# Expert feed-forward stage: placement of the scatter-add of one expert pair's output, and of the scatter-matrix transposes, relative to the next pair's down projection

A Trainium2 kernel in raw Bass, reviewed for correctness before it was run.

## The reference

~~~python
import math
import jax, jax.numpy as jnp
from jax import lax
import numpy as np
D_MODEL = 1024
BATCH = 1
SEQ = 512
DEPTH = 2
CHUNK = 64
N_MIXERS = 2
N_A = (DEPTH + 1) // 2
N_B = DEPTH // 2
D_RNN = D_MODEL
RG_BLOCKS = 4
RG_BW = D_RNN // RG_BLOCKS
CONV_W = 4
RG_C = 8.0
SB_HEADS = 16
SB_HEAD_DIM = D_MODEL // SB_HEADS
Q_BLOCK = 128
D_FF = int(math.ceil(8 * D_MODEL / 3 / 256) * 256)
RMS_EPS = 1e-6
def _rmsnorm(x, g):
    x32 = x.astype(jnp.float32)
    y = x32 * lax.rsqrt(jnp.mean(x32 * x32, axis=-1, keepdims=True) + RMS_EPS)
    return (y * g.astype(jnp.float32)).astype(x.dtype)
def _causal_depthwise_conv(x, w, b):
    c = x.shape[-1]
    y = lax.conv_general_dilated(
        x, w.astype(x.dtype)[:, None, :], window_strides=(1,),
        padding=[(CONV_W - 1, 0)], dimension_numbers=("NWC", "WIO", "NWC"),
        feature_group_count=c)
    return y + b.astype(x.dtype)
def _linear_scan(a, u):
    def combine(l, r):
        a_l, b_l = l
        a_r, b_r = r
        return a_l * a_r, a_r * b_l + b_r
    _, h = lax.associative_scan(combine, (a, u), axis=1)
    return h
def _rglru_mixer(h, w_in, conv_w, conv_b, w_r, b_r, w_i, b_i, lam, w_out):
    bsz, s, _ = h.shape
    proj = h @ w_in.astype(h.dtype)
    gate_br, x_br = proj[..., :D_RNN], proj[..., D_RNN:]
    gate = jax.nn.gelu(gate_br, approximate=True)
    xc = _causal_depthwise_conv(x_br, conv_w, conv_b)
    xg = xc.reshape(bsz, s, RG_BLOCKS, RG_BW).astype(jnp.float32)
    r = jax.nn.sigmoid(jnp.einsum("bsnc,ncd->bsnd", xg, w_r.astype(jnp.float32)).reshape(bsz, s, D_RNN)
                       + b_r.astype(jnp.float32))
    i = jax.nn.sigmoid(jnp.einsum("bsnc,ncd->bsnd", xg, w_i.astype(jnp.float32)).reshape(bsz, s, D_RNN)
                       + b_i.astype(jnp.float32))
    log_a = RG_C * r * jax.nn.log_sigmoid(lam.astype(jnp.float32))
    a = jnp.exp(log_a)
    mult = jnp.sqrt(jnp.maximum(-jnp.expm1(2.0 * log_a), 0.0))
    u = mult * (i * xc.astype(jnp.float32))
    hs = _linear_scan(a, u)
    y = (hs * gate.astype(jnp.float32)).astype(h.dtype)
    return y @ w_out.astype(h.dtype)
def _stick_breaking_attention(q, k, v):
    bsz, nh, s, dh = q.shape
    nq = s // Q_BLOCK
    scale = 1.0 / math.sqrt(dh)
    k32 = k.astype(jnp.float32)
    v32 = v.astype(jnp.float32)
    key_pos = jnp.arange(s)
    q_blocks = q.reshape(bsz, nh, nq, Q_BLOCK, dh).transpose(2, 0, 1, 3, 4)
    starts = jnp.arange(nq) * Q_BLOCK
    def block(args):
        qb, start = args
        z = jnp.einsum("bhqd,bhkd->bhqk", qb.astype(jnp.float32), k32) * scale
        q_pos = start + jnp.arange(Q_BLOCK)
        mask = key_pos[None, :] < q_pos[:, None]
        log_beta = jax.nn.log_sigmoid(z)
        log_1m = jnp.where(mask, jax.nn.log_sigmoid(-z), 0.0)
        suffix = lax.cumsum(log_1m, axis=3, reverse=True) - log_1m
        wts = jnp.where(mask, jnp.exp(log_beta + suffix), 0.0)
        return jnp.einsum("bhqk,bhkd->bhqd", wts, v32)
    out = lax.map(block, (q_blocks, starts))
    return out.transpose(1, 2, 0, 3, 4).reshape(bsz, nh, s, dh).astype(q.dtype)
def _sb_mixer(h, w_qkv, w_out):
    bsz, s, _ = h.shape
    qkv = (h @ w_qkv.astype(h.dtype)).reshape(bsz, s, 3, SB_HEADS, SB_HEAD_DIM)
    qkv = qkv.transpose(2, 0, 3, 1, 4)
    o = _stick_breaking_attention(qkv[0], qkv[1], qkv[2])
    o = o.transpose(0, 2, 1, 3).reshape(bsz, s, D_MODEL)
    return o @ w_out.astype(h.dtype)
def _swiglu(h, w_gate, w_up, w_down):
    g = h @ w_gate.astype(h.dtype)
    u = h @ w_up.astype(h.dtype)
    return (jax.nn.silu(g) * u) @ w_down.astype(h.dtype)
def first_inputs(seed: int = 0) -> dict:
    key = jax.random.key(seed)
    ks = jax.random.split(key, 20)
    f32 = jnp.float32
    def nrm(k, shape, fan_in):
        return jax.random.normal(k, shape, f32) * (fan_in ** -0.5)
    a0 = jax.random.uniform(ks[10], (N_A, D_RNN), f32, 0.9, 0.999)
    base = a0 ** (1.0 / RG_C)
    lam = jnp.log(base) - jnp.log1p(-base)
    return {
        "x": jax.random.normal(ks[0], (BATCH, SEQ, D_MODEL), f32),
        "norm_mix_g": 1.0 + 0.02 * jax.random.normal(ks[1], (DEPTH, D_MODEL), f32),
        "norm_ffn_g": 1.0 + 0.02 * jax.random.normal(ks[2], (DEPTH, D_MODEL), f32),
        "a_w_in": nrm(ks[3], (N_A, D_MODEL, 2 * D_RNN), D_MODEL),
        "a_conv_w": nrm(ks[4], (N_A, CONV_W, D_RNN), CONV_W),
        "a_conv_b": 0.01 * jax.random.normal(ks[5], (N_A, D_RNN), f32),
        "a_w_r": nrm(ks[6], (N_A, RG_BLOCKS, RG_BW, RG_BW), RG_BW),
        "a_b_r": 0.01 * jax.random.normal(ks[7], (N_A, D_RNN), f32),
        "a_w_i": nrm(ks[8], (N_A, RG_BLOCKS, RG_BW, RG_BW), RG_BW),
        "a_b_i": 0.01 * jax.random.normal(ks[9], (N_A, D_RNN), f32),
        "a_lambda": lam,
        "a_w_out": nrm(ks[11], (N_A, D_RNN, D_MODEL), D_RNN),
        "b_w_qkv": nrm(ks[12], (N_B, D_MODEL, 3 * D_MODEL), D_MODEL),
        "b_w_out": nrm(ks[13], (N_B, D_MODEL, D_MODEL), D_MODEL),
        "ffn_w_gate": nrm(ks[14], (DEPTH, D_MODEL, D_FF), D_MODEL),
        "ffn_w_up": nrm(ks[15], (DEPTH, D_MODEL, D_FF), D_MODEL),
        "ffn_w_down": nrm(ks[16], (DEPTH, D_FF, D_MODEL), D_FF),
        "final_g": 1.0 + 0.02 * jax.random.normal(ks[17], (D_MODEL,), f32),
    }
def first_block(x, norm_mix_g, norm_ffn_g, a_w_in, a_conv_w, a_conv_b, a_w_r, a_b_r,
              a_w_i, a_b_i, a_lambda, a_w_out, b_w_qkv, b_w_out,
              ffn_w_gate, ffn_w_up, ffn_w_down, final_g):
    for layer in range(DEPTH):
        h = _rmsnorm(x, norm_mix_g[layer])
        if layer % N_MIXERS == 0:
            j = layer // N_MIXERS
            mix = _rglru_mixer(h, a_w_in[j], a_conv_w[j], a_conv_b[j], a_w_r[j], a_b_r[j],
                               a_w_i[j], a_b_i[j], a_lambda[j], a_w_out[j])
        else:
            j = layer // N_MIXERS
            mix = _sb_mixer(h, b_w_qkv[j], b_w_out[j])
        x = x + mix
        h = _rmsnorm(x, norm_ffn_g[layer])
        x = x + _swiglu(h, ffn_w_gate[layer], ffn_w_up[layer], ffn_w_down[layer])
    return _rmsnorm(x, final_g)
DEPTH_2 = 1
GRID_W = 64
HEAD_DIM = 64
NA_HEADS = 8
NA_KH_MAX = 8
NA_KW = 16
NA_QBLK = 16
NA_BAND = 2 * NA_KW
NA_W = NA_HEADS * HEAD_DIM
GQA_HEADS = 8
GQA_KV_HEADS = 2
GQA_QBLK = 128
ROPE_THETA = 10000.0
GQA_Q_W = GQA_HEADS * HEAD_DIM
GQA_KV_W = GQA_KV_HEADS * HEAD_DIM
MEM_TOKENS = 256
MEM_HEADS = 4
MEM_HEAD_DIM = 128
MEM_W = MEM_HEADS * MEM_HEAD_DIM
N_BRANCH = 3
BRANCH_WIDTH = 512
GATE_W = N_BRANCH * D_MODEL
IN_W = 3 * NA_W + GQA_Q_W + 2 * GQA_KV_W + MEM_W + GATE_W
N_EXPERTS = 16
EC_CAPACITY_FACTOR = 2
D_FF_EXPERT = 1024
LN_EPS = 1e-5
DN_ALPHA = (2 * DEPTH_2) ** 0.25
DN_BETA = (8 * DEPTH_2) ** -0.25
NEG_INF = -1e30
def _split_points():
    sizes = (NA_W, NA_W, NA_W, GQA_Q_W, GQA_KV_W, GQA_KV_W, MEM_W)
    return tuple(int(v) for v in np.cumsum(sizes))
def layer_norm(x, g, b):
    xf = x.astype(jnp.float32)
    mu = jnp.mean(xf, axis=-1, keepdims=True)
    var = jnp.mean(jnp.square(xf - mu), axis=-1, keepdims=True)
    return ((xf - mu) * lax.rsqrt(var + LN_EPS) * g.astype(jnp.float32) + b.astype(jnp.float32)).astype(x.dtype)
def rms_norm(x, g):
    xf = x.astype(jnp.float32)
    ms = jnp.mean(jnp.square(xf), axis=-1, keepdims=True)
    return (xf * lax.rsqrt(ms + RMS_EPS) * g.astype(jnp.float32)).astype(x.dtype)
def axial_rope_tables(seq_len):
    t = jnp.arange(seq_len)
    row = (t // GRID_W).astype(jnp.float32)
    col = (t % GRID_W).astype(jnp.float32)
    half = HEAD_DIM // 2
    inv = ROPE_THETA ** (-jnp.arange(0, half, 2, dtype=jnp.float32) / half)
    ang = jnp.concatenate([row[:, None] * inv, col[:, None] * inv], axis=-1)
    return jnp.cos(ang), jnp.sin(ang)
def apply_rope(x, cos, sin):
    xf = x.astype(jnp.float32)
    x1, x2 = xf[..., 0::2], xf[..., 1::2]
    c, s = cos[None, :, None, :], sin[None, :, None, :]
    out = jnp.stack([x1 * c - x2 * s, x1 * s + x2 * c], axis=-1).reshape(x.shape)
    return out.astype(x.dtype)
def neighbourhood_attention(q, k, v, rpb):
    S, H, dh = q.shape
    rows = S // GRID_W
    kh = min(NA_KH_MAX, rows)
    ncb = GRID_W // NA_QBLK
    qg = q.reshape(rows, ncb, NA_QBLK, H, dh)
    kg = k.reshape(rows, GRID_W, H, dh)
    vg = v.reshape(rows, GRID_W, H, dh)
    r = jnp.arange(rows)
    row_start = jnp.clip(r - kh // 2, 0, rows - kh)
    key_rows = row_start[:, None] + jnp.arange(kh)
    cb = jnp.arange(ncb)
    band_start = jnp.clip(cb * NA_QBLK - NA_KW // 2, 0, GRID_W - NA_BAND)
    key_cols = band_start[:, None] + jnp.arange(NA_BAND)
    ri = key_rows[:, None, :, None]
    ci = key_cols[None, :, None, :]
    k_blk = kg[ri, ci]
    v_blk = vg[ri, ci]
    qcol = cb[:, None] * NA_QBLK + jnp.arange(NA_QBLK)
    col_start = jnp.clip(qcol - NA_KW // 2, 0, GRID_W - NA_KW)
    kc = key_cols[:, None, :]
    in_win = (kc >= col_start[:, :, None]) & (kc < col_start[:, :, None] + NA_KW)
    dr = key_rows - r[:, None]
    dc = jnp.clip(kc - qcol[:, :, None] + NA_KW - 1, 0, 2 * NA_KW - 2)
    bias = rpb[:, (dr + NA_KH_MAX - 1)[:, None, None, :, None], dc[None, :, :, None, :]]
    scores = jnp.einsum('rcqhd,rckwhd->hrcqkw', qg, k_blk,
                        preferred_element_type=jnp.float32) * (1.0 / math.sqrt(dh))
    scores = jnp.where(in_win[None, None, :, :, None, :], scores + bias.astype(jnp.float32), NEG_INF)
    p = jax.nn.softmax(scores, axis=(-2, -1))
    out = jnp.einsum('hrcqkw,rckwhd->rcqhd', p.astype(v.dtype), v_blk)
    return out.reshape(S, H * dh)
def gqa_attention(q, k, v, q_gain, k_gain, cos, sin):
    q = apply_rope(rms_norm(q, q_gain), cos, sin)
    k = apply_rope(rms_norm(k, k_gain), cos, sin)
    B, S, Hq, dh = q.shape
    hkv = k.shape[2]
    grp = Hq // hkv
    nblk = S // GQA_QBLK
    qb = q.reshape(B, nblk, GQA_QBLK, hkv, grp, dh).transpose(1, 0, 3, 4, 2, 5)
    scale = 1.0 / math.sqrt(dh)
    def block(qi):
        s = jnp.einsum('bkgqd,bskd->bkgqs', qi, k, preferred_element_type=jnp.float32) * scale
        p = jax.nn.softmax(s, axis=-1)
        return jnp.einsum('bkgqs,bskd->bqkgd', p.astype(v.dtype), v)
    out = lax.map(block, qb)
    return out.transpose(1, 0, 2, 3, 4, 5).reshape(B, S, Hq * dh)
def memory_attention(q, mk, mv):
    B, S, H, dm = q.shape
    s = jnp.einsum('bshd,bmhd->bhsm', q, mk, preferred_element_type=jnp.float32) * (1.0 / math.sqrt(dm))
    p = jax.nn.softmax(s, axis=-1)
    return jnp.einsum('bhsm,bmhd->bshd', p.astype(mv.dtype), mv).reshape(B, S, H * dm)
def expert_choice_ffn(x, w_router, w_gate_up, w_down):
    B, T, D = x.shape
    cap = EC_CAPACITY_FACTOR * T // N_EXPERTS
    logits = jnp.einsum('btd,de->bte', x, w_router, preferred_element_type=jnp.float32)
    aff = jax.nn.softmax(logits, axis=-1)
    gate, idx = lax.top_k(jnp.swapaxes(aff, 1, 2), cap)
    bidx = jnp.arange(B)[:, None, None]
    xs = x[bidx, idx]
    h = jnp.einsum('becd,edf->becf', xs, w_gate_up)
    hg, hu = jnp.split(h, 2, axis=-1)
    ye = jnp.einsum('becf,efd->becd', jax.nn.silu(hg) * hu, w_down)
    ye = ye * gate[..., None].astype(ye.dtype)
    return jnp.zeros_like(x).at[bidx, idx].add(ye)
def second_inputs(seed: int = 0) -> dict:
    key = jax.random.key(seed)
    ks = jax.random.split(key, 20)
    def nrm(k, shape, scale):
        return jax.random.normal(k, shape, jnp.float32) * scale
    return {
        "x": nrm(ks[0], (BATCH, SEQ, D_MODEL), 1.0),
        "mem": nrm(ks[1], (BATCH, MEM_TOKENS, D_MODEL), 1.0),
        "w_in": nrm(ks[2], (DEPTH_2, D_MODEL, IN_W), D_MODEL ** -0.5),
        "b_gate": nrm(ks[3], (DEPTH_2, GATE_W), 0.1),
        "na_rpb": nrm(ks[4], (DEPTH_2, NA_HEADS, 2 * NA_KH_MAX - 1, 2 * NA_KW - 1), 0.05),
        "gqa_q_gain": 1.0 + nrm(ks[5], (DEPTH_2, HEAD_DIM), 0.1),
        "gqa_k_gain": 1.0 + nrm(ks[6], (DEPTH_2, HEAD_DIM), 0.1),
        "w_mem_kv": nrm(ks[7], (DEPTH_2, D_MODEL, 2 * MEM_W), D_MODEL ** -0.5),
        "w_branch": nrm(ks[8], (DEPTH_2, N_BRANCH, BRANCH_WIDTH, D_MODEL), BRANCH_WIDTH ** -0.5),
        "w_out": nrm(ks[9], (DEPTH_2, D_MODEL, D_MODEL), D_MODEL ** -0.5 * DN_BETA),
        "ln1_g": 1.0 + nrm(ks[10], (DEPTH_2, D_MODEL), 0.1),
        "ln1_b": nrm(ks[11], (DEPTH_2, D_MODEL), 0.02),
        "w_router": nrm(ks[12], (DEPTH_2, D_MODEL, N_EXPERTS), D_MODEL ** -0.5),
        "w_gate_up": nrm(ks[13], (DEPTH_2, N_EXPERTS, D_MODEL, 2 * D_FF_EXPERT), D_MODEL ** -0.5),
        "w_down": nrm(ks[14], (DEPTH_2, N_EXPERTS, D_FF_EXPERT, D_MODEL), D_FF_EXPERT ** -0.5 * DN_BETA),
        "ln2_g": 1.0 + nrm(ks[15], (DEPTH_2, D_MODEL), 0.1),
        "ln2_b": nrm(ks[16], (DEPTH_2, D_MODEL), 0.02),
    }
def second_block(x, mem, w_in, b_gate, na_rpb, gqa_q_gain, gqa_k_gain, w_mem_kv, w_branch, w_out,
              ln1_g, ln1_b, w_router, w_gate_up, w_down, ln2_g, ln2_b):
    B, S, D = x.shape
    M = mem.shape[1]
    cos, sin = axial_rope_tables(S)
    for l in range(DEPTH_2):
        z = jnp.einsum('bsd,df->bsf', x, w_in[l])
        q_na, k_na, v_na, q_g, k_g, v_g, q_m, gate_logits = jnp.split(z, _split_points(), axis=-1)
        rpb = na_rpb[l]
        y_na = lax.map(lambda qkv: neighbourhood_attention(qkv[0], qkv[1], qkv[2], rpb),
                       (q_na.reshape(B, S, NA_HEADS, HEAD_DIM),
                        k_na.reshape(B, S, NA_HEADS, HEAD_DIM),
                        v_na.reshape(B, S, NA_HEADS, HEAD_DIM)))
        y_gqa = gqa_attention(q_g.reshape(B, S, GQA_HEADS, HEAD_DIM),
                              k_g.reshape(B, S, GQA_KV_HEADS, HEAD_DIM),
                              v_g.reshape(B, S, GQA_KV_HEADS, HEAD_DIM),
                              gqa_q_gain[l], gqa_k_gain[l], cos, sin)
        mkv = jnp.einsum('bmd,df->bmf', mem, w_mem_kv[l])
        mk, mv = jnp.split(mkv, 2, axis=-1)
        y_mem = memory_attention(q_m.reshape(B, S, MEM_HEADS, MEM_HEAD_DIM),
                                 mk.reshape(B, M, MEM_HEADS, MEM_HEAD_DIM),
                                 mv.reshape(B, M, MEM_HEADS, MEM_HEAD_DIM))
        branches = jnp.stack([y_na, y_gqa, y_mem], axis=2)
        proj = jnp.einsum('bsgk,gkd->bsgd', branches, w_branch[l])
        gates = jax.nn.sigmoid(gate_logits + b_gate[l]).reshape(B, S, N_BRANCH, D)
        merged = jnp.sum(gates * proj, axis=2)
        mix = jnp.einsum('bsd,de->bse', merged, w_out[l])
        x = layer_norm(DN_ALPHA * x + mix, ln1_g[l], ln1_b[l])
        ffn = expert_choice_ffn(x, w_router[l], w_gate_up[l], w_down[l])
        x = layer_norm(DN_ALPHA * x + ffn, ln2_g[l], ln2_b[l])
    return x
def setup_inputs(seed=0):
    out = dict(first_inputs(seed))
    for name, value in second_inputs(seed + 1).items():
        if name != "x":
            out[name + "_2"] = value
    return out
def reference(
    x, norm_mix_g, norm_ffn_g, a_w_in, a_conv_w, a_conv_b, a_w_r, a_b_r, a_w_i, a_b_i, a_lambda,
    a_w_out, b_w_qkv, b_w_out, ffn_w_gate, ffn_w_up, ffn_w_down, final_g, mem_2, w_in_2,
    b_gate_2, na_rpb_2, gqa_q_gain_2, gqa_k_gain_2, w_mem_kv_2, w_branch_2, w_out_2, ln1_g_2,
    ln1_b_2, w_router_2, w_gate_up_2, w_down_2, ln2_g_2, ln2_b_2,
):
    x = first_block(
        x, norm_mix_g, norm_ffn_g, a_w_in, a_conv_w, a_conv_b, a_w_r, a_b_r, a_w_i, a_b_i,
        a_lambda, a_w_out, b_w_qkv, b_w_out, ffn_w_gate, ffn_w_up, ffn_w_down, final_g,
    )
    return second_block(
        x, mem_2, w_in_2, b_gate_2, na_rpb_2, gqa_q_gain_2, gqa_k_gain_2, w_mem_kv_2,
        w_branch_2, w_out_2, ln1_g_2, ln1_b_2, w_router_2, w_gate_up_2, w_down_2, ln2_g_2,
        ln2_b_2,
    )
_drawn_inputs = setup_inputs
def setup_inputs(seed=0):
    import zlib
    import numpy as np
    out = dict(_drawn_inputs(seed))
    spreads = {}
    factors = {'norm_mix_g': 2.92,
     'a_b_r': 8.0,
     'a_b_i': 8.0,
     'b_gate_2': 8.0,
     'na_rpb_2': 29.273,
     'gqa_q_gain_2': 8.0,
     'gqa_k_gain_2': 8.0,
     'ln2_b_2': 2.75}
    for name, (base, spread) in spreads.items():
        noise = np.random.default_rng([zlib.crc32(name.encode()), seed]).standard_normal(out[name].shape)
        drawn = base * np.exp(spread * noise) if base else spread * noise
        out[name] = __import__('jax').numpy.asarray(drawn.astype(out[name].dtype))
    for name, factor in factors.items():
        out[name] = (out[name] * factor).astype(out[name].dtype)
    return out
~~~

## The kernel before

This version passed the check below.

Parts that the change does not touch are left out, as marked.

~~~python
import math
from collections import namedtuple
from contextlib import ExitStack
import numpy as np
import concourse.bass as bass
from concourse import mybir
F = mybir.dt.float32
R = mybir.dt.float32r
B16 = mybir.dt.bfloat16
ALU = mybir.AluOpType
ACT = mybir.ActivationFunctionType
AX = mybir.AxisListType
T = 512
D = 1024
DC = 8
FF = 2816
FH = 11
ALPHA = 2.0 ** 0.25
RMS_EPS = 1e-6
LN_EPS = 1e-5
NRAW = 6
NLATE = 4
NSPL = 3
AHEAD = 2
NE = 16
CAP = 64
NEARLY = 10
NRING = 16
SPARE = ((4, 23), (0, 39), (1, 39))
NBACK = 4
NGATE = 5
NWARM = 21
VEC = {}
# ... lines 34 to 39 left out
NVEC = _at
CST = {}
# ... lines 42 to 46 left out
NCST = _at
NORMS = (("gmix", 0), ("gffn", 0), ("gmix", 8), ("gffn", 8), ("gfin", 0))
OFF = (0, 512, 1024, 896)
WID = (512, 384, 256, 128)
BAND = (0, 8, 24, 32)
# ... lines 52 to 553 left out
        return {"n": 4, "there": lambda: f"q{c}" in there, "score": score, "turn": turn}
    def na_pair(c):
        def project():
            for i, name in enumerate(("nq", "nk", "nv")):
                def done(name=name):
                    o.add(name, c)
                    o.release((name, c), "scaled", name, c)
                yield from o.lin_steps((name, c), [("w2", (4 * i + c,), 8)], "h", done, size=2)
                if i == 1 and c == 0:
                    o.add("na_bias", 0)
                    o.add("na_mask", 0, 0)
            yield
            if c == 0:
                yield
            for j in range(2):
                natural(("nvn", c, j))
            there.add(("na", c))
        def score(u, k):
            for y in range(2):
                o.claim("ns", c, u, y)
            o.add("na_score", c, u)
            for y in range(2):
                o.release(("ns", c, u, y), "masked", "ns", c, u, y)
        def turn(u, k):
            o.claim("nt", c, u)
            o.add("na_turn", c, u)
            o.release(("nt", c, u), "turn", "nt", c, u)
            if c < 3:
                o.add("na_mask", c + 1, u)
            if (c, u) == (0, 3):
                o.add("na_bias", 3)
            def values():
                if u == 0:
                    claim_out("no", c)
                o.add("na_values", c, u)
                if u == 3:
                    release_out(("no", c), "lo", "b", c)
            return values
        return {"n": 4, "there": lambda: ("na", c) in there, "score": score, "turn": turn, "qkv": project}
    na_pairs = [na_pair(c) for c in range(4)]
    def gqa_work():
        br = branches(2, 2)
        for c in range(1, 4):
            q = rope(f"q{c}", 12 + c, 2)
            for w in "qqqqbbqbbqbb" if c == 1 else "qqqqbbqbbqbbbb":
                step(q if w == "q" else br)
                yield
        yield from br
        yield from na_pairs[0]["qkv"]()
    def na_work():
        br = branches(1, 2)
        for c in range(1, 4):
            q = na_pairs[c]["qkv"]()
            for w in "qqqqqqqqqqqqbbbbqqbbbbbbbb":
                step(q if w == "q" else br)
                yield
        yield from br
        for d in range(2):
            yield from gate(0, d, 2)
    staged([gqa_pair(c) for c in range(4)], gqa_work(), [4, 3], 1, last_values)
    o.add("na_bias", 1)
    for u in range(1, 4):
        o.add("na_mask", 0, u)
    o.add("na_bias", 2)
    staged(na_pairs, na_work(), [5], 1)
    for b in (6, 7):
        o.freed[b] = obank[b]
    o.only(*range(8))
    for d in range(DC):
        o.add("final_x", d)
        finish(branch(0, d))
        o.add("merged", d)
    for tb in range(4):
        for h in range(2):
            o.claim("mix", tb, h)
    o.add("residual")
    us = []
    for k in range(DC):
        us.append(o.unit("w2o", (slice(None), slice(None), k), 8))
        o.add("split", us[k] + AHEAD)
        if k < 5:
            o.add("mix", k, us[k], range(4))
    return us
def experts_order(o, us):
    def block(tb, *between):
        for k in range(5, DC):
            o.add("mix", k, us[k], (tb,))
            for f, a in between:
                if a == k:
                    f()
        for h in range(2):
            o.add("stat", 0, tb, h)
        o.add("norm", 0, tb)
        for h in range(2):
            o.release(("mix", tb, h), *(("lnx", "x", 0, tb), ("ln", "x", 0, tb))[h])
    def turned(tb):
        def run():
            for h in range(2):
                o.claim("xt", tb, h)
            o.add("x_turn", tb)
            o.release(("xt", tb, 0), "xnat", tb)
            o.release(("xt", tb, 1), "route", "xt", tb)
        return run
    o.add("upto")
    block(0)
    block(1)
    turned(0)()
    o.claim("lg", 0)
    block(2, (turned(1), 7))
    block(3, (turned(2), 6))
    for tb in range(3):
        o.add("logits", tb)
    for part in range(4):
        o.claim("xt", 3, part)
    o.add("x_turn", 3)
    for part in range(4):
        o.release(("xt", 3, part), *(("xnat", "xt3", part) if part < 2 else ("route", "xt3", part)))
    o.add("evict_lg", 0, 3)
    o.release(("lg", 0), "xnat", "lt")
    o.claim("lg", 3)
    o.add("logits", 3)
    o.add("evict_lg", 3, 4)
    o.release(("lg", 3), "route", "lt")
    o.claim("lgt")
    o.add("turn_lg", 0, 3)
    o.add("turn_lg", 3, 4)
    o.claim("warm")
    o.add("affinity")
    o.add("xh_last")
    o.release(("lgt",), "route", "sub")
    o.claim("aft")
    o.add("turn_af")
    o.add("warm", 0, 30)
    o.add("topk")
    o.release(("aft",), "route", "out", 0)
    o.claim("least")
    o.add("least")
    o.claim("pos")
    o.add("warm", 1, 2)
    o.add("places")
    o.add("warm", 2, 5)
    o.release(("warm",), "ex", "warm", 2)
    o.release(("least",), "route", "chosen")
    o.release(("pos",), "route", "pq")
    def gather(q, d):
        o.claim("ga", q, d)
        o.add("gather", q, d)
        o.release(("ga", q, d), "xs", q, d)
    def scatter(i, *tbs):
        for tb in tbs:
            for h in range(2):
                o.claim("sc", i, tb, h)
                o.add("scatter", i, tb, h)
                o.release(("sc", i, tb, h), "xup", "sc", i, tb, h)
    def back(c):
        if c == 0:
            o.add("ident")
        if c:
            o.claim("xb", c - 1)
            o.add("back_turn", c - 1)
            o.release(("xb", c - 1), "xup", "back", c - 1)
        if c < DC:
            o.claim("xr", c)
            o.add("back", c)
            o.release(("xr", c), "back", c)
    def carry(tb, *halves):
        for h in halves:
            o.claim("fin", tb, h)
            o.add("carry", tb, h)
    for i in range(8):
        q = i // 2
        for n in range(4):
            o.claim("h", i, n)
        if i == 0:
            o.add("one_hot", 0)
            gather(0, 0)
            gather(0, 1)
        for k in range(8):
            o.add("up", i, k)
            if i % 2 and i < 7 and k % 2:
                gather(q + 1, k - 1)
                gather(q + 1, k)
            if i == 0 and k % 2 and k < 7:
                gather(0, k + 1)
                gather(0, k + 2)
            if i == 7 and 1 <= k < 5:
                scatter(6, k - 1)
                o.add("halves", k - 1)
            elif i == 7 and k >= 5 and k < 7:
                carry(k - 5, 0, 1)
            elif i == NBACK:
                back(k)
        if i == NBACK:
            back(DC)
        for n in range(2):
            o.add("silu", i, n)
            o.release(("h", i, n), "silu", i, n)
            o.release(("h", i, 2 + n), "mul", i, n)
        if i == 0:
            o.add("alpha")
        elif i < 7:
            scatter(i - 1, *range(4))
        for half in range(2):
            o.claim("ht", i, half)
            o.add("h_turn", i, half)
            o.release(("ht", i, half), "turn", "ht", i, half)
            if i % 2 == 0 and half == 0:
                o.claim("gw", q)
                o.add("slot_gates", q)
                o.release(("gw", q), "xs", "gw", q)
        for n in range(2):
            o.claim("y", i, n)
        def y_out(n):
            o.add("y_out", i, n)
            o.release(("y", i, n), "lo", "y2", i, n)
        if i == 7:
            break
        for k in range(4):
            o.add("down", i, k)
            if i % 2 == 0 and k == 0:
                for j in range(2):
                    o.claim("gt", "e", q, j)
                    o.add("scatter_t", q, j)
                    o.release(("gt", "e", q, j), "turn", "gt", q, j)
                if q < 3:
                    o.add("one_hot", q + 1)
        y_out(0)
        y_out(1)
    def scattered(h, *tbs):
        for tb in tbs:
            o.add("scatter", 7, tb, h)
    o.add("down", 7, 0)
    o.add("down", 7, 1)
    carry(2, 0, 1)
    o.add("down_half", 0, 0)
    o.add("down_half", 0, 1)
    y_out(0)
    o.add("down_half", 1, 0)
    scattered(0, 0, 1, 2)
    for tb in range(3):
        o.add("stat", 1, tb, 0)
    o.add("down_half", 1, 1)
    carry(3, 0)
    scattered(0, 3)
    y_out(1)
    o.add("stat", 1, 3, 0)
    scattered(1, 0, 1, 2)
    carry(3, 1)
    scattered(1, 3)
    def normed(tb):
        o.add("norm", 1, tb)
        o.release(("fin", tb, 0), "lnx", "x", 1, tb)
        if tb % 2 == 0:
            o.release(("fin", tb, 1), "lnx", "x", 1, tb, 1)
        for c in (0, 2):
            if tb % 2 == 0:
                o.claim("ot", tb // 2, c)
            o.add("out_turn", tb, c)
    def right(tb):
        o.add("norm_right", tb)
        o.release(("fin", tb, 1), "ln", "x", 1, tb)
        for c in (4, 6):
            o.claim("ot", tb // 2, c)
            o.add("out_turn", tb - 1, c)
            o.add("out_turn", tb, c)
    for tb in range(4):
        o.add("stat", 1, tb, 1)
        if tb:
            normed(tb - 1)
    right(1)
    normed(3)
    right(3)
    for half in range(2):
        for c in range(0, DC, 2):
            o.add("out", half, c)
def whole_order():
    o = Order()
    rglru_order(o)
    ffn_order(o, 0, 2)
    sb_order(o)
    ffn_order(o, 1, 4)
    us = mixer2_order(o)
    o.n_dense = len(o.units)
    experts_order(o, us)
    return o
def program(nc, I, OUT, plan, stop=None):
    o = whole_order()
    S = {}
    with ExitStack() as ctx:
        def sb(name, shape, dt=F, cx=None):
            return (cx or ctx).enter_context(nc.sbuf_tensor(name, shape, dt))
        def signal(name, step=1):
            S[name] = Signal(ctx.enter_context(nc.semaphore("s_" + name)), plan[name] if plan is not None else None, step)
            return S[name]
        PS = ctx.enter_context(nc.psum_tensor("PS", [128, 8, 512], F))
        X = sb("X", [128, DC, T])
        V = sb("V", [128, NVEC])
        C = sb("C", [128, NCST])
        LC = sb("LC", [128, 16])
        WRT = sb("WRT", [128, DC, NE])
        AF = sb("AF", [128, 4 * NE])
        PO = sb("PO", [128, 4 * NE])
        SM = sb("SM", [128, 16])
        PICK = sb("PICK", [128, 16])
        LV = sb("LV", [128, 1])
        dense = ExitStack()
        RS = sb("RS", [128, T], F, dense)
        ST = sb("ST", [128, T], F, dense)
        SQ = sb("SQ", [128, 2, T], F, dense)
        SA = sb("SA", [128, T], F, dense)
        HH = sb("HH", [128, DC, T], R, dense)
        HL = sb("HL", [128, DC, T], R, dense)
        RAW = [sb(f"RAW{i}", [128, 1024], F, dense) for i in range(NLATE)]
        pa = ExitStack()
        RAW += [sb(f"RAW{i}", [128, 1024], F, pa) for i in range(NLATE, NRAW)]
        pa.close()
        XT = sb("XT", [128, 2, 4, 256], F, dense)
        WH = [sb(f"WH{i}", [128, 1024], R, dense) for i in range(NSPL)]
        WL = [sb(f"WL{i}", [128, 1024], R, dense) for i in range(NSPL)]
        GX = sb("GX", [128, 2, T], F, dense)
        ph = ExitStack()
        pa = ExitStack()
        S0 = sb("S0", [128, DC, T], F, pa)
        pa.close()
        YH = sb("YH", [128, DC, T], R, ph)
        YL = sb("YL", [128, DC, T], R, ph)
        XB = [sb(f"XB{i}", [128, T + 4], F, ph) for i in range(2)]
        XC = [sb(f"XC{i}", [128, T], F, ph) for i in range(4)]
        XCH = [sb(f"XCH{i}", [128, T], R, ph) for i in range(4)]
        XCL = [sb(f"XCL{i}", [128, T], R, ph) for i in range(4)]
        GG = [sb(f"GG{i}", [128, T], F, ph) for i in range(2)]
        RI = [sb(f"RI{i}", [128, 2, T], F, ph) for i in range(2)]
        pa = ExitStack()
        ON = sb("ON", [128, 128], F, pa)
        WM = sb("WM", [128, T], R, pa)
        pa.close()
        TA = [sb(f"TA{i}", [128, 3, T], F, ph) for i in range(2)]
        ph.close()
        MH, ML, G1, S1, U1 = [None] * 2, [None] * 2, [None] * 2, [None] * 2, [None] * 2
        for l in range(2):
            ph = ExitStack()
            MH[l] = sb(f"MH{l}", [128, FH, T], R, ph)
            ML[l] = sb(f"ML{l}", [128, FH, T], R, ph)
            G1[l] = sb(f"G1{l}", [128, 2, T], F, ph)
            S1[l] = sb(f"S1{l}", [128, 2, T], F, ph)
            U1[l] = sb(f"U1{l}", [128, 2, T], F, ph)
            ph.close()
        ph = ExitStack()
        OH = sb("OH", [128, DC, T], R, ph)
        OL = sb("OL", [128, DC, T], R, ph)
        QK = [sb(f"QK{i}", [128, 3, T], F, ph) for i in range(2)]
        VN = [sb(f"VN{i}", [128, T], F, ph) for i in range(2)]
        ZP = [sb(f"ZP{i}", [128, 1280], F, ph) for i in range(2)]
        WT = [sb(f"WT{i}", [128, 1280], F, ph) for i in range(2)]
        IB = sb("IB", [128, 256], B16, ph)
        ph.close()
        ph = ExitStack()
        YP = [sb(f"YP{i}", [128, 2, 4, T], R, ph) for i in range(2)]
        ACC = sb("ACC", [128, DC, T], F, ph)
        HB = sb("HB", [128, 24], F, ph)
        pa = ExitStack()
        pk = ExitStack()
        AT = sb("AT", [128, 4, T], F, pk)
        pk.close()
        VZ = sb("VZ", [128, 2, T], F, pa)
        KS = sb("KS", [128, 2, T], R, pa)
        pm = ExitStack()
        MKV = sb("MKV", [128, 4, 2, 256], F, pm)
        QM = sb("QM", [128, 2, T], F, pm)
        PM = [sb(f"PM{i}", [128, 256], F, pm) for i in range(3)]
        PT = [sb(f"PT{i}", [128, 2, T], F, pm) for i in range(2)]
        pm.close()
        pg = ExitStack()
        GT2 = [sb("GT2", [128, 2, 4, 256], F, pg), XT]
        PG = [sb(f"PG{i}", [128, T], F, pg) for i in range(4)]
        pg.close()
        pn = ExitStack()
        BM = [None] * 4
        NV, BI = [None] * 2, [None] * 2
        for i in (1, 2, 3):
            BM[i] = sb(f"BM{i}", [128, 2, 256], F, pn)
        NV[1] = sb("NV1", [128, 1024], F, pn)
        BI[1] = sb("BI1", [128, 2, 384], F, pn)
        sb("gqa_end", [128, 768], F, pn)
        NB = sb("NB", [128, 4, 256], F, pn)
        NV[0] = sb("NV0", [128, 1024], F, pn)
        BM[0] = sb("BM0", [128, 2, 256], F, pn)
        BI[0] = sb("BI0", [128, 2, 384], F, pn)
        pn.close()
        pa.close()
        GH = sb("GH", [128, DC, T], R, ph)
        GL = sb("GL", [128, DC, T], R, ph)
        ph.close()
        dense.close()
        px = ExitStack()
        pa = ExitStack()
        XF = sb("XF", [128, 4, D], F, pa)
        pa.close()
        XL = sb("XL", [128, 4, D], R, px)
        early = [sb(f"SL{i}", [128, 2048], F, px) for i in range(3)]
        XH = sb("XH", [128, 4, D], R, px)
        pa = ExitStack()
        WK = sb("WK", [64, 256], F, pa)
        UT = sb("UT", [128, 256], R, pa)
        CH = sb("CH", [128, 8 * NE], R, pa)
        PQ = sb("PQ", [128, 8 * NE], F, pa)
        LT = sb("LT", [128, T], F, pa)
        AP2 = sb("AP2", [128, 2, 2, 32], F, pa)
        T8 = sb("T8", [64, CAP + 1], F, pa)
        TB = sb("TB", [NE, CAP + 1], F, pa)
        TH = sb("TH", [NE, 1], F, pa)
        pa.close()
        XS = sb("XS", [128, DC, 256], F, px)
        PE = sb("PE", [128, 4, 256], R, px)
        HG = [sb("HG", [128, 512], F, px)[:, :], C[:, CST["ones"] + 2048:CST["ones"] + 2560]]
        HT = [t.rearrange("p (c n) -> p c n", n=128) for t in HG]
        late = [sb(f"SL{i}", [128, 2048], F, px) for i in (15, 10, 11)]
        early += [sb(f"SL{i}", [128, 2048], F, px) for i in range(3, 9)]
        early += [C[:, CST["ones"]:CST["ones"] + 2048]]
        late += [sb(f"SL{i}", [128, 2048], F, px) for i in (12, 13, 14)]
        x_slots = [X[:, 4 * i:4 * i + 4, :].rearrange("p c t -> p (c t)") for i in range(2)]
        pa = ExitStack()
        once = [sb("SL16", [128, 2048], F, pa)]
        pa.close()
        YOH = sb("YOH", [128, D], R, px)
        YOL = sb("YOL", [128, D], R, px)
        GT = [sb(f"GT{i}", [128, T], R, px) for i in range(2)]
        SL = early + late + once + x_slots
        assert CST["ones"] + 2560 == NCST and len(early) == NEARLY and len(SL) == NRING + len(SPARE)
        BN = sb("BN", [128, 4, 2, 6], F, px)
        MV = sb("MV", [128, 4, 2], F, px)
        SD = sb("SD", [128, 3, 4], F, px)
        GA = sb("GA", [128, 8], F, px)
        IR = sb("IR", [128, 128], R, px)
# ... lines 988 to 1007 left out
        MF = AT[:, :, :].rearrange("p a (b n) -> p (a b) n", n=256)
        MMH = YP[1][:, 0, :, :].rearrange("p a (b n) -> p (a b) n", n=256)
        MML = YP[1][:, 1, :, :].rearrange("p a (b n) -> p (a b) n", n=256)
        NQ = [AT[:, 2 - 2 * i:4 - 2 * i, :] for i in range(2)]
        VG, Z = VZ[:, 0, :], VZ[:, 1, :]
        VC = GX[:, 0, :]
        FLOOR = PO[:, 0:8]
        RQ = {f"q{c}": AF[:, 8 * (c % 2):8 * (c % 2) + 8] for c in range(4)}
        ROPE = {"k": (KS[:, 0, :], KS[:, 1, :])}
        for c in range(4):
            ROPE[f"q{c}"] = YP[1][:, 0, c, :], YP[1][:, 1, c, :]
        BEFORE = {"q0": "k", "q1": "q0", "q2": "q1", "q3": "q2"}
        NT = [t[:, :].rearrange("p (j n) -> p j n", n=128) for t in (ST, SA)]
# ... lines 1021 to 1198 left out
        def act_program(e):
            for c in range(DC):
                e.dma_start(X[:, c, :], I["x"][:, c, :]).then_inc(*d_x[c].did())
            for kind, *a in o.steps:
# ... lines 1203 to 1315 left out
                elif kind == "gate2":
                    g, d = a
                    G = ACC[:, d, :] if g == 2 else GX[:, d % 2, :]
# ... lines 1319 to 1532 left out
        def dve_program(e):
            for kind, *a in o.steps:
# ... lines 1535 to 1710 left out
                elif kind == "gate2":
                    g, d = a
                    G = ACC[:, d, :] if g == 2 else GX[:, d % 2, :]
# ... lines 1714 to 1718 left out
                elif kind == "branch":
                    g, d = a
                    G = ACC[:, d, :] if g == 2 else GX[:, d % 2, :]
# ... lines 1722 to 1778 left out
                elif kind == "gqa_score":
# ... lines 1780 to 1795 left out
                    for y in range(2):
                        P = PG[2 * (u % 2) + y][:, :]
# ... lines 1798 to 1975 left out
                elif kind == "back_turn":
                    c, = a
                    e.wait_ge(*tr("xb", c))
                    e.tensor_tensor(X[:, c, :], X[:, c, :], bank("xb", c), ALU.add).then_inc(*xup.did("back", c))
                elif kind == "scatter" and a[0] < 7:
                    i, tb, h = a
                    y, new = rows(tb, h), bank("sc", i, tb, h).rearrange("p (c t) -> p c t", c=4)
# ... lines 1983 to 2065 left out
        def pe_program(e):
            for kind, *a in o.steps:
# ... lines 2068 to 2472 left out
                elif kind == "down_half":
# ... lines 2474 to 2481 left out
                    if x:
                        m.then_inc(*ex.did("y", 7, n))
                elif kind == "scatter":
                    i, tb, h = a
                    if tb == 0:
# ... lines 2487 to 2537 left out
def _consts():
# ... lines 2539 to 2566 left out
    put("iota", np.tile(np.arange(1, 65, dtype=np.float32), (128, 1)))
# ... lines 2568 to 2629 left out
def _build(nc, arrays, plan, stop=None):
    aps = {n: nc.dram_tensor(f"in_{n}_dram", a.shape, mybir.dt.from_np(a.dtype), kind="ExternalInput").ap()
           for n, a in arrays.items()}
    out = nc.dram_tensor("out_dram", (DC, 128, T), F, kind="ExternalOutput").ap()
# ... lines 2634 to 2645 left out
~~~

## The change

The scatter of pair i-1 used to run as one block of eight PSUM results between the SiLU of pair i and the turn of its hidden state. The change spreads it over the down projection of pair i: token block 0 after `down` k=0, block 1 after k=1, blocks 2 and 3 after k=2. The turn can then start earlier, and vector-engine evictions overlap dense matmuls. The transposes that rebuild `GT` for the next four experts, and the next `one_hot`, move from k=0 to k=3 so that they still follow the scatter. Pair 0 has nothing to scatter and keeps them at k=0.

~~~diff
--- before.py
+++ after.py
@@ -750,10 +750,8 @@
             o.release(("h", i, n), "silu", i, n)
             o.release(("h", i, 2 + n), "mul", i, n)
         if i == 0:
             o.add("alpha")
-        elif i < 7:
-            scatter(i - 1, *range(4))
         for half in range(2):
             o.claim("ht", i, half)
             o.add("h_turn", i, half)
             o.release(("ht", i, half), "turn", "ht", i, half)
@@ -769,15 +767,17 @@
         if i == 7:
             break
         for k in range(4):
             o.add("down", i, k)
-            if i % 2 == 0 and k == 0:
+            if i % 2 == 0 and k == (3 if i else 0):
                 for j in range(2):
                     o.claim("gt", "e", q, j)
                     o.add("scatter_t", q, j)
                     o.release(("gt", "e", q, j), "turn", "gt", q, j)
                 if q < 3:
                     o.add("one_hot", q + 1)
+            if 0 < i < 7 and k < 3:
+                scatter(i - 1, *((0,), (1,), (2, 3))[k])
         y_out(0)
         y_out(1)
     def scattered(h, *tbs):
         for tb in tbs:
~~~

## The check

The check is the build for the chip, then a run in the instruction-level simulator with its race detector on. The run must end, and the outputs must be finite and agree with the reference within bounds. The ways it can end:

A. it passes
B. a data race: two accesses to the same memory (SBUF, PSUM or DRAM) that nothing orders, a PSUM bank conflict among them
C. a semaphore race: a wait that different increments can meet, or an increment or clear that is not ordered with a wait and can change what the wait sees
D. deadlock or hang: instructions wait on each other for ever, whether the build finds the cycle, the simulator stops, or the run times out
E. NaN or inf turns up in an output or on the way
F. wrong values: finite, but they differ from the reference by more than the check allows
G. a read of memory that was never written or still holds another tile's data, or an access out of bounds
H. the build refuses the kernel: no space, an operand or instruction that the hardware rules do not allow, or a check of the builder such as low-precision accumulation
I. the chip stops the program with an error

## The review, before the run

PE, ACT, DVE and Pool walk the same `o.steps`, so the change only permutes steps. The question is which dependency relied on the old permutation. Several wait lines are not shown. They are judged from the visible claims and releases, and from the old order having passed.

**Coverage.** The old branch ran `scatter(i - 1, *range(4))` for i=1..6. The new guard is `0 < i < 7 and k < 3` with `((0,), (1,), (2, 3))[k]`. Each i still emits blocks 0, 1, 2, 3 once each, with h inner. i=7 breaks before this loop and keeps its own `scatter(6, k - 1)`. Count and order within a scatter are unchanged, so the PE branch `if tb == 0:` still comes first.

**GT, two buffers.** This is the real hazard. At even i, `scatter(i-1)` reads the odd half of the previous q, and `scatter_t(q, 0..1)` causes both halves to be rewritten. Leaving `scatter_t` at k=0 would destroy `GT[1]` under blocks 1 to 3. With `k == (3 if i else 0)` the transposes follow every scatter matmul on PE. The eviction needs the transposed bank, and PE matmuls complete in program order (the Trainium skill, "TensorE: Matmul & The Clock Gate"). The next reader is `scatter(i)` in `down(i+1)`, or in `up(7)` for i=6. Both come after the `turn` eviction in step order.

**YOH/YOL, one buffer.** `y_out(i)` overwrites what `scatter(i-1)` reads. The last scatter is after k=2, and `down(i,3)` then closes the y banks. A wait on finished y therefore still covers the scatter reads. Putting a scatter at k=3 would have broken this; none is there. The alias with `SL16` is unaffected: unit 23 belongs to i=0 (24 units per pair).

**X.** The spare weight slots in X end at unit 39, the last `up` unit of i=1. `scatter(0)` now runs in `down(1)`, later than before. Each scatter stays inside its own i, so the order against `back` at i=4 holds: 0..2 before, 3 after. At i=4, `h_turn` now separates `back_turn` from `scatter(3)`. It depends on `mul`, which DVE runs after `back_turn`, so ordering is tighter. Between `scatter(i-1)` and `scatter(i)`, DVE does `y_out(i)`, whose `lo` signal feeds `scatter(i)`.

**PE tile (one-hot).** `one_hot(q+1)` still follows `scatter_t(q)` and `slot_gates(q)`. Its first gather is in `up(2q+1)` after k=1, still later.

**PSUM banks.** During `down`, y holds two banks. Each `sc` or `gt` is claimed and released singly, so the peak is three of eight. With oldest-first reuse, eight `sc` claims rotate over six banks, each released by `xup`. The tight place, four `h` plus four `fin` at i=7, is unchanged. The y groups stay open while other banks receive scatter matmuls; `first_mm` clears only its own bank and quadrants (the Trainium skill, "PSUM — Partial Sum Buffer"). The old code already interleaved `gt` between `down` steps.

**Semaphores.** Signals take their counts from a plan keyed by event, so moving steps moves both the increment and its wait value. `xup` serves `sc` and `back`, whose visible increment is on DVE. `turn` serves `ht` and `gt`; the hidden code was already valid with these interleaved. Single ownership of `turn` cannot be seen.

**Deadlock.** Every moved claim depends on releases earlier in the list. DVE meets the `sc` evictions before `one_hot` and `y_out`, matching PE.

**HG/HT.** The old scatter could have hidden a missing wait on `mul` before `h_turn`. Pairs 0 and 7 have no scatter there and passed, so the wait must exist.

**Numerics.** X receives the same adds in the same order. Shapes, dtypes and allocations are unchanged.

**Least trusted place:** the hidden waits around `GT` and `YOH` reuse at even i, where only one `down` step separates the last scatter from the overwrite.

Chances: A 90%, B 4%, C 1%, D 2%, E 0.5%, F 1%, G 0.5%, H 1%, I 0%.

Forecast: A

## The result

The version passed the check.

## An earlier try

An earlier version of this change deadlocked:

~~~text
DeadlockException: Deadlock detected!
simulate(): machine quiescent with 22 timeline(s) still parked — deadlock:
  core 0 I-15935: parked on DeviceAcquire { device: Engine { engine: PE, component: WAIT_STAGE }, role: OTHER, parts: DeviceParts { mask: 65535, mode: 0 } }
  core 0 I-15935: parked on SemWait { wait: SyncWait { sync_type: semaphore, id: 153, ant_name: Some("s_turn"), wait_mode: sem_ge_imm, wait_value: Some(74), wait_reg: None }, receive_overhead_ns: 29 }
  core 0 I-15936: parked on DeviceAcquire { device: Engine { engine: PE, component: WAIT_STAGE }, role: OTHER, parts: DeviceParts { mask: 65535, mode: 0 } }
  core 0 I-15938: parked on DeviceAcquire { device: Engine { engine: PE, component: WAIT_STAGE }, role: OTHER, parts: DeviceParts { mask: 65535, mode: 0 } }
  core 0 I-15939: parked on DeviceAcquire { device: Engine { engine: PE, component: WAIT_STAGE }, role: OTHER, parts: DeviceParts { mask: 65535, mode: 0 } }
  core 0 I-15941: parked on DeviceAcquire { device: Engine { engine: PE, component: WAIT_STAGE }, role: OTHER, parts: DeviceParts { mask: 65535, mode: 0 } }
[cut]
~~~

From that version to this one:

~~~diff
--- before.py
+++ after.py
@@ -762,19 +762,19 @@
         for n in range(2):
             o.claim("y", i, n)
         def y_out(n):
             o.add("y_out", i, n)
             o.release(("y", i, n), "lo", "y2", i, n)
         if i == 7:
             break
         for k in range(4):
             o.add("down", i, k)
-            if i % 2 == 0 and k == 0:
+            if i % 2 == 0 and k == (3 if i else 0):
                 for j in range(2):
                     o.claim("gt", "e", q, j)
                     o.add("scatter_t", q, j)
                     o.release(("gt", "e", q, j), "turn", "gt", q, j)
                 if q < 3:
                     o.add("one_hot", q + 1)
             if 0 < i < 7 and k < 3:
                 scatter(i - 1, *((0,), (1,), (2, 3))[k])
         y_out(0)
~~~

## Which parts matter

Each of these was run through the same check:

- the change without its part at lines 754 to 755 (from `elif i < 7:`) of the kernel before: deadlocked ("DeadlockException: Deadlock detected! / simulate(): machine quiescent with 23 timeline(s) still parked — deadlock: /   core 0 I-15766: parked on DeviceAcquire { device: Engine { engine: PE, component: WAIT_STAGE }, role: OTHER, parts: DeviceParts { mask: 65535, mode: 0 } }")
- the change without its part at lines 773 to 773 (from `if i % 2 == 0 and k == 0:`) of the kernel before: deadlocked ("DeadlockException: Deadlock detected! / simulate(): machine quiescent with 22 timeline(s) still parked — deadlock: /   core 0 I-15935: parked on DeviceAcquire { device: Engine { engine: PE, component: WAIT_STAGE }, role: OTHER, parts: DeviceParts { mask: 65535, mode: 0 } }")

## Why

**The order of `GT`.** At even i of 2 or more, `scatter(i - 1)` reads the scatter matrix of the previous q, and `scatter_t(q, j)` starts its replacement. In the passing version the code order in the down loop is: blocks 0, 1 and 2–3 of `scatter(i - 1)` after k=0, 1 and 2, then `scatter_t` after k=3, by `k == (3 if i else 0)`. Every reader stands before the transposes and before their `"turn"` release. Whichever engine copies the transposed bank into `GT` can wait for those readers, because all of them come earlier in the list.

**The slip that breaks it.** The earlier try differs in that one condition: `k == 0` for every even i. The run with the part at line 773 left out is the same program, and it deadlocked with the same count of 22 parked timelines and the same I-15935. So k=0 for every even i cannot stay once the scatters sit inside the loop.

In that version the code order at even i of 2 or more is: `down` k=0, the two `scatter_t` with their `"turn"` releases, `one_hot` where q < 3, then all four blocks of `scatter(i - 1)`, spread over k=0 to 2. The printed waiter is on PE: `s_turn` at or above 74. Signal `turn` is raised by the reader that empties an `ht` or `gt` bank, and that stands earlier in the list than the scatters.

The reading that fits is a cycle. The copy of `gt` into `GT` stands first and waits until `scatter(i - 1)` has finished with the old matrix. PE, at or before the end of those scatters, waits for that copy's `turn` increment, probably to reuse a `gt` bank. With two banks held by `y` and oldest-first reuse, eight `sc` claims rotate over six, so a bank that held `gt` comes round before the eighth. PE cannot reach the scatter that the copy needs.

As a partial check, count `turn` increments in the earlier try from the first `ht`: two `ht` and two `gt` at i=0, two `ht` at i=1, two `ht` and two `gt` at i=2. The copy of `("gt", 1, 1)` is the tenth. The value 74 would fit if 64 came before the expert stage; the visible `nt` releases give 16 and the rest are left out.

**Pair 0.** It has nothing to scatter, so `scatter_t` at k=0 has no earlier reader to respect. The readers of its two matrices come in `down(1)` and `down(2)`.

**Removing the old block.** With lines 754 to 755 kept, each of i=1 to 6 claims and releases the same eight `("sc", i - 1, tb, h)` names twice. That version deadlocked. It shows that the move must be a move and not a copy; it does not show which duplicated event closed the cycle.

**`YOH` and `YOL`.** `y_out(i)` overwrites what `scatter(i - 1)` reads. The last scatter follows k=2, and `down(i, 3)` comes after it on PE, so a wait for the finished y also covers the scatter reads. Scattering after k=3 could remove that cover; not run.

**Sums.** `X` still receives each `(i, tb, h)` once and in the same order. The outputs agreed with the reference, and the race detector was silent.

**Not settled.** The list of parked timelines is cut, and the copy's wait on `GT` lies in lines left out. The second half of the cycle is therefore inferred. Placing `scatter_t` at k=3 for pair 0 as well, or at k=2 after the scatters, is not run.

## On a chip

The pass does not show that the new placement is faster on a chip, since no timing is shown. It also leaves open whether every bank hand-over between PE and the copying engine is strict enough on silicon: the Trainium skill, "PSUM — Partial Sum Buffer", states that a collision in one bank and quadrant is not stalled but raises an error and can return wrong data.

## The review in hindsight

The forecast was right. The deciding step was the `GT` paragraph: it singled out `scatter_t` at k=0 as the placement that must not remain and saw that `k == (3 if i else 0)` puts the transposes behind every scatter matmul. The runs confirm that this one condition separates passing from failing.

Two details were off. The review wrote that leaving `scatter_t` at k=0 "would destroy `GT[1]` under blocks 1 to 3". In the loop the `scatter_t` branch stands above the `scatter` line, so block 0 would follow it too. And the reported result was a hang and not an overwrite, which fits a wait that holds the overwrite back.

The deadlock paragraph was also too weak as a test: "Every moved claim depends on releases earlier in the list". That sentence is equally true of the version that deadlocked. The missing half is the buffer wait: an eviction placed earlier can wait for a reader placed later. Asking of each `release` whether its copy needs a later step would have tested for this deadlock directly, instead of by way of the `GT` paragraph.

## What to carry to other kernels

When steps move in a list that all engines walk in order, check the waits of the copies that empty banks as well as the bank claims: a copy into a buffer must wait for every reader of that buffer's old contents, and is best placed after them in the list. If it stands before them, a correct wait can turn the hazard into a deadlock instead of wrong data. When readers move later, the step that starts refilling their buffer may have to move with them, and the old place must be removed: here leaving out either of these two parts of the change hung.
